# A change to a kernel

A Trainium2 kernel in raw Bass. Each change is traced through the code before it is run; then its result is given, and at the end why.

## The inputs

From the reference program:

~~~python
D_MODEL = 1024
BATCH = 1
SEQ = 512
DEPTH = 2
N_EVEN = (DEPTH + 1) // 2
N_ODD = DEPTH // 2
M_WIDTH = D_MODEL // 2
M_HEADS = 4
M_HEAD_DIM = M_WIDTH // M_HEADS
M_CONV = 4
QKV_BLOCK = 4
M_CHUNK = 64
S_WIDTH = D_MODEL // 2
S_GROUP = 16
S_GROUPS = S_WIDTH // S_GROUP
S_STATE = 64
DT_MIN = 1e-3
DT_MAX = 1e-1
IN_EVEN = 2 * M_WIDTH + S_WIDTH
MIX_EVEN = M_WIDTH + S_WIDTH
H_EXPAND = 128
H_HEADS = D_MODEL // H_EXPAND
H_WIDTH = H_HEADS * H_EXPAND
H_CHUNK = 64
IN_ODD = 4 * H_WIDTH
D_FF = -(-8 * D_MODEL // (3 * 256)) * 256
EPS = 1e-6
GRID_W = 64
CHUNK = 128
Q_BLOCK = 128
N_HEADS = 8
N_KV_HEADS = 2
HEAD_DIM = 64
GQA_GROUP = N_HEADS // N_KV_HEADS
ATTN_WIDTH = N_HEADS * HEAD_DIM
KV_WIDTH = N_KV_HEADS * HEAD_DIM
SG_HEADS = 8
SG_HEAD_DIM = 64
SG_WIDTH = SG_HEADS * SG_HEAD_DIM
MIX_WIDTH = ATTN_WIDTH + SG_WIDTH
IN_WIDTH = ATTN_WIDTH + 2 * KV_WIDTH + 2 * SG_WIDTH
D_FF_2 = 2816
CONV_W = 3
ROPE_THETA = 10000.0
_drawn_inputs = setup_inputs
def setup_inputs(seed=0):
    out = dict(first_inputs(seed))
    for name, value in second_inputs(seed + 1).items():
        if name != "x":
            out[name + "_2"] = value
    return out
def setup_inputs(seed=0):
    import zlib
    import numpy as np
    out = dict(_drawn_inputs(seed))
    spreads = {}
    factors = {'ab_conv_b': 3.871,
     'ab_a_re': 8.0,
     'ab_b_glu': 8.0,
     'c_lb_raw': 7.497,
     'q_norm_g_2': 7.096,
     'k_norm_g_2': 7.112,
     'sg_norm_g_2': 6.507,
     'sg_b_2': 3.343,
     'conv_b_2': 5.971}
    for name, (base, spread) in spreads.items():
        noise = np.random.default_rng([zlib.crc32(name.encode()), seed]).standard_normal(out[name].shape)
        drawn = base * np.exp(spread * noise) if base else spread * noise
        out[name] = __import__('jax').numpy.asarray(drawn.astype(out[name].dtype))
    for name, factor in factors.items():
        out[name] = (out[name] * factor).astype(out[name].dtype)
    return out
~~~

## The kernel

This version passes the check below. Parts that the changes do not touch are left out, as marked.

~~~python
from contextlib import ExitStack, contextmanager
import numpy as np
import concourse.bass as bass
from concourse import mybir
F32 = mybir.dt.float32
F32R = mybir.dt.float32r
ALU = mybir.AluOpType
ACT = mybir.ActivationFunctionType
AX = mybir.AxisListType
P = 128
SEQ = 512
D = 1024
KD = D // P
TT = SEQ // P
D_FF = 2816
KF = D_FF // P
# ... lines 17 to 23 stand in the diff
BY_VECTOR = tuple(u for u in range(UNITS) if u % 5 in (1, 3))
AB_ORDER = (0, 1, 2, 3, 8, 9, 10, 11, 4, 5, 6, 7)
PARTNERS = (4, 0, 1, 2, 3)
# ... lines 27 to 43 left out
GROUPS, GW, STATE = 32, 16, 64
# ... lines 45 to 48 left out
HEAD = 64
# ... lines 50 to 57 left out
def plan_rows():
    at = 0
    for name, count in (("norm", 64), ("attn_norm", 16), ("ffn_norm", 16), ("conv_w", 16), ("conv_b", 4),
                        ("mh_gain", 4), ("skip", 4), ("s5_d", 4),
                        ("b_glu", 4), ("lb_raw", 16), ("c_gain", 8), ("attn_gain", 8), ("sg_gain", 8),
# ... lines 63 to 97 left out
class Count:
    def __init__(self):
        self.seen, self.shift = {}, {}
    def __call__(self, sem, by=1):
        self.seen[sem.name] = self.seen.get(sem.name, 0) + by
        return self.now(sem)
    def now(self, sem):
        value = self.seen.get(sem.name, 0)
        return value if sem.name not in self.shift else self.shift[sem.name] + value
    @contextmanager
    def loop(self, eng, times, per):
        before = dict(self.seen)
# ... lines 110 to 118 left out
def program(nc, a):
    ctx = ExitStack()
    with ctx:
# ... lines 122 to 129 left out
        def sem(name):
            return ctx.enter_context(nc.semaphore(name))
# ... lines 132 to 144 left out
        shifted, ident, ones = lead[:, 0:2 * P], lead[:, P:2 * P], lead[:, 2 * P:3 * P]
# ... lines 146 to 164 left out
        def m(name, shape, kb, dt=F32):
            assert M0 + 1024 * kb + 4 * int(np.prod(shape[1:])) <= M1, name
            return place(name, shape, dt, at=M0 + int(1024 * kb))
# ... lines 168 to 201 left out
        s5_v = place("s5_v", [P, 16, GROUPS])
# ... lines 203 to 257 left out
        mixed = m("mixed", [P, SEQ], 44)
# ... lines 259 to 263 left out
        prob = tmp
        prob_t = [m("prob_t0", [P, TT, SEQ], 64), m("prob_t1", [P, TT, SEQ], 26),
                  hm("prob_t2", [P, TT, SEQ], 0), hm("prob_t3", [P, TT, SEQ], 16)]
        qk_sq = m("qk_sq", [P, 5, SEQ], 72)
        oa_parts = m("oa_parts", [P, 4, 2, SEQ], 72, F32R)
# ... lines 269 to 279 stand in the diff
        head_dev = small[:, 64:64 + 40]
        head_scale = small[:, 152:152 + 40]
        gate_dev = small[:, 104:104 + 32]
        top_score = small[:, 136:140]
        shift = small[:, 140:144]
        total = small[:, 192:208]
        share = small[:, 208:224]
        part_dev = small[:, 224:232]
        part_inv = small[:, 232:240]
        bank = [ctx.enter_context(nc.psum_tensor(f"bank{b}", [P, 512], F32)) for b in range(8)]
        us_dram = nc.dram_tensor("us_dram", [4 * P, STEP, CH], F32, kind="Internal").ap()
        ys_dram = nc.dram_tensor("ys_dram", [4 * P, STEP, CH], F32, kind="Internal").ap()
        bank_free = [sem(f"bank{b}_free") for b in range(8)]
# ... lines 293 to 306 left out
        inv_ready, scale_ready, pool_step, pool_part = (sem(k) for k in ("inv_ready", "scale_ready", "pool_step", "pool_part"))
# ... lines 308 to 319 left out
        qk_squared, qk_in, qk_summed, qk_rooted, qk_inverted, qk_spread, k_turned, q_turned = (
            sem(f"qk_{k}") for k in ("squared", "in", "summed", "rooted", "inverted", "spread", "k", "q"))
        qk_moved = [sem(f"qk_moved{v}") for v in range(2)]
        k_swapped, v_in, v_turned, v_copied = (sem(k) for k in ("k_swapped", "v_in", "v_turned", "v_copied"))
        vv_in, sgw_turned, sgw_copied, vv_turned, vv_copied, vv_summed, vv_rooted, vv_normal, gate_mixed, gated_ready = (
            sem(k) for k in ("vv_in", "sgw_turned", "sgw_copied", "vv_turned", "vv_copied", "vv_summed", "vv_rooted",
                             "vv_normal", "gate_mixed", "gated_ready"))
# ... lines 327 to 335 stand in the diff
            sem(f"lstm_{k}") for k in ("soft_ready", "tops_ready", "stab_ready", "low_row", "column_out", "top_out",
                                       "diag_ready", "weight_ready", "scored", "weighed"))
        num_out, num_in, var_ready, dev_ready, head_scaled, head_turned, skip_ready = (
# ... lines 339 to 342 left out
        out_turned, out_ready, out_copied, out_stored = (sem(f"out_{k}") for k in ("turned", "ready", "copied", "stored"))
# ... lines 344 to 347 left out
        parts = [["ab_in", "ab_glu", "ab_out"], ["ffn1", "ffn2"], ["c_in", "c_out"], ["ffn1", "ffn2"],
# ... lines 349 to 352 left out
        N_SLABS = sum(SIZE[s] for part in parts for s in part)
        def col(name, i=0):
            c = ROWS[name] + i
            return par[:, c:c + 1]
# ... lines 357 to 366 left out
        def load_twice(queue, landed, src, first):
            r, b = first % P, first // P
            for h in range(2):
                queue.dma_start(rows[r:r + src.shape[0], b, HEAD * h:HEAD * h + HEAD], src).then_inc(landed, 16)
# ... lines 371 to 373 left out
        def _(sp):
# ... lines 375 to 399 left out
            def pairs(w, v, at):
# ... lines 401 to 455 left out
            def ffn(i):
                pairs(a["ffn_w1"][i], a["ffn_w3"][i], 0)
# ... lines 458 to 463 left out
            def conv_ffn(i):
                pairs(a["w_up_2"][i], a["w_up_2"][i], D_FF)
# ... lines 466 to 476 left out
        def _(pool):
            n = Count()
            load_rows(pool, gains_in, a["norm_g"].rearrange("l j (k p) -> (l j k) p", p=P), ROWS["norm"])
            def add_squares(sq, ring=KD):
                n(sq_ready, 1)
                for k in range(1, KD - 1):
                    pool.wait_ge(sq_ready, n(sq_ready))
                    if k > 1:
                        pool.wait_ge(pool_step, n(pool_step))
# ... lines 486 to 507 stand in the diff
                pool.wait_ge(top_ready, n(top_ready))
                nc.gpsimd.tensor_scalar(shift[:, c:c + 1], top_score[:, c:c + 1], -1.0, head_scale[:, k:k + 1],
                                        ALU.mult, ALU.mult).then_inc(max_ready, 1)
            pool.wait_ge(raw_full[RING - 1], 16)
            for key, name in (("attn_norm_g_2", "attn_norm"), ("ffn_norm_g_2", "ffn_norm"), ("ab_conv_b", "conv_b"),
                              ("ab_mh_gain", "mh_gain"), ("ab_skip", "skip"), ("ab_d", "s5_d"), ("ab_b_glu", "b_glu"),
                              ("c_lb_raw", "lb_raw"), ("c_g_gain", "c_gain"), ("attn_out_g_2", "attn_gain"),
# ... lines 515 to 544 left out
            for i in range(2):
# ... lines 546 to 550 left out
                for h in range(8):
                    pool.dma_start(sgb[HEAD * (h % 2):HEAD * (h % 2) + HEAD, h // 2],
                                   a["sg_b_2"][i, h].partition_broadcast(HEAD)).then_inc(late_in, 16)
                pool.wait_ge(qk_in, i + 1)
                for place_, j in enumerate(PARTNERS):
                    moved = qk_moved[place_ % 2]
                    if place_ >= 2:
                        pool.wait_ge(moved, n.now(moved))
                    if place_ == 4:
                        pool.wait_ge(q_roped, 4 * i + 1)
                    for r in range(8):
                        to, at_ = (P // 8) * r, (P // 8) * (r ^ 1)
# ... lines 563 to 579 stand in the diff
            n = Count()
            at = {"slab": 0, "bank": 0}
            def take(b):
                pe.wait_ge(bank_free[b], n(bank_free[b]))
                return bank[b]
            def product(hi, lo, slabs, tiles, last=None, halfway=None, turn_at=KD // 2, each=None):
                for _ in range(tiles):
                    out = take(at["bank"] % RING)
                    kt = 0
                    for many in slabs:
                        s = at["slab"] % RING
                        pe.wait_ge(lo_done, n(lo_done))
                        for k in range(many):
                            if last and kt == sum(slabs) - 1:
                                pe.wait_ge(*last)
# ... lines 595 to 608 left out
            def products(hi, lo, slabs, tiles, last=None):
                times = tiles // RING
                per = [(lo_done, RING * len(slabs))] + [(bank_free[b], 1) for b in range(RING)]
                if times == 1:
                    product(hi, lo, slabs, RING, last)
                    return
                with n.loop(pe, times, per):
                    product(hi, lo, slabs, RING, last)
                at["slab"] += (times - 1) * RING * len(slabs)
                at["bank"] += (times - 1) * RING
            def spin(out, times):
                for _ in range(times):
                    nc.tensor.matmul(out[:, 0:P], ident, ident, start=True, stop=True)
            def open_group(hi, lo, highs=None, spins=0):
# ... lines 623 to 627 left out
                def part(k, first, last):
# ... lines 629 to 684 left out
            for t in range(TT + 1):
# ... lines 686 to 691 left out
                if t == 1:
                    pe.wait_ge(gains_in, 16 * row_dmas[gains_in])
                    nc.tensor.transpose(take(7)[:, 0:GAINS], rows[0:GAINS, 0], ident[0:GAINS, 0:GAINS]).then_inc(gains_turned, 1)
# ... lines 695 to 717 left out
            def turn_rows():
# ... lines 719 to 721 left out
                for b in range(ROW_BLOCKS):
                    r, c = block_rows(b), P * (b % 4)
                    nc.tensor.transpose(outs[b // 4][:, c:c + r], rows[0:r, b], ident[0:r, 0:r]).then_inc(par_turned, 1)
            def project():
# ... lines 726 to 729 left out
                nc.tensor.transpose(take(3)[:, 0:2 * GROUPS], s5_rows[:], ident[0:2 * GROUPS, 0:2 * GROUPS]).then_inc(s5_rows_turned, 1)
# ... lines 731 to 852 left out
            def tops(h):
                out = take(TOP_BANKS[h])
                nc.tensor.matmul(out[:], ident[0:M_HEADS, h:h + 1].to_broadcast([M_HEADS, P]), rowv[:, 3], start=True, stop=True).then_inc(top_out, 1)
# ... lines 856 to 1011 left out
            def gated(i):
# ... lines 1013 to 1044 left out
                for t in range(TT):
                    out = take(4 + t)
                    for f in range(4):
                        mm = nc.tensor.transpose(out[:, f * P:(f + 1) * P], vva[:, f, t * P:(t + 1) * P], ident)
# ... lines 1049 to 1058 left out
                def mix(j):
# ... lines 1060 to 1063 left out
                    for t in range(TT):
                        for hh in range(2):
                            mm = nc.tensor.matmul(out[HEAD * hh:HEAD * hh + HEAD, t * P:(t + 1) * P],
                                                  vv_tok[:, t, (2 * j + hh) * HEAD:(2 * j + hh + 1) * HEAD],
                                                  sgw_t[:, 2 * j + hh], start=True, stop=True)
# ... lines 1069 to 1076 left out
                def values(j, t):
                    b = VALUE_BANKS[i][j % 2]
# ... lines 1079 to 1082 left out
                    q = slice(t * P, (t + 1) * P)
                    for s in range(TT):
                        for h in (2 * j, 2 * j + 1):
                            r = HEAD * (h % 2)
                            mm = nc.tensor.matmul(out[r:r + HEAD, q], v_tok[:, s, HEAD * (h // 4):HEAD * (h // 4) + HEAD],
                                                  prob_t[h % 4][:, s, q], start=(s == 0), stop=(s == TT - 1))
                    if t == TT - 1:
                        mm.then_inc(head_done, 1)
                def turn_values():
                    out = take(5)
                    pe.wait_ge(v_in, n(v_in))
# ... lines 1094 to 1117 stand in the diff
                    if u == 1:
                        turn_values()
                    j, piece = (u - TT - 1) // (2 * TT), (u - TT - 1) % (2 * TT)
                    if j == 3:
                        values(3, piece)
                    elif j >= 0 and piece % 2:
# ... lines 1124 to 1132 stand in the diff
                first = at["bank"]
                def half(out, s, k0, k, hi, lo):
                    for w, v in ((w_hi, hi), (w_lo, hi), (w_hi, lo)):
# ... lines 1136 to 1141 left out
                for k in range(4):
                    pe.wait_ge(ua_split, n(ua_split))
# ... lines 1144 to 1148 left out
                pe.wait_ge(ua_summed, n(ua_summed))
                pe.wait_ge(oa_summed, n(oa_summed))
                for v, term in enumerate((ua_sum, oa_sum)):
# ... lines 1152 to 1155 left out
                for k in range(4):
                    pe.wait_ge(oa_split, n(oa_split))
                    for out, s in zip(outs, slots):
                        mm = half(out, s, 0, k, oa_hi, oa_lo)
                        if k == 3:
                            mm.then_inc(slab_done, 1)
                    if k == 1:
                        spreads = take(7), take((first + GROUP) % RING)
                        pe.wait_ge(inv_ready, n(inv_ready))
                        for v, out in enumerate(spreads):
                            for t in range(TT):
                                mm = nc.tensor.transpose(out[:, t * P:(t + 1) * P],
                                                         part_inv[:, TT * v + t:TT * v + t + 1].to_broadcast([P, P]), ident)
                        mm.then_inc(scale_ready, 1)
                for m_ in range(GROUP, KD):
# ... lines 1171 to 1173 left out
                    for k in range(4):
                        half(out, s, 0, k, oa_hi, oa_lo)
# ... lines 1176 to 1188 left out
            pe.wait_ge(x_ready, KD * (1 + len(parts)))
# ... lines 1190 to 1196 left out
        def _(act):
            n = Count()
            at = {"split": 0, "bank": 0}
            def split():
                if at["split"] < N_SLABS:
                    s = at["split"] % RING
                    act.wait_ge(raw_full[s], n(raw_full[s], 16))
                    nc.scalar.activation(w_hi[:, s], w_raw[:, s], ACT.Copy).then_inc(hi_done, 1)
# ... lines 1205 to 1223 left out
            def keep(k):
                act.wait_ge(x_raw_turned, k + 1)
                nc.scalar.activation(x[:, k], bank[k][:], ACT.Copy).then_inc(x_ready, 1)
                act.drain().then_inc(bank_free[k], 1)
            def high_of_normal(k):
                act.wait_ge(x_hat_turned, k + 1)
                nc.scalar.activation(h_hi[:, k], bank[4 + k % 4][:], ACT.Copy, scale=col("norm", k)).then_inc(h_high, 1)
# ... lines 1231 to 1237 left out
            def leave(y, sq, slabs, gain):
                first = at["bank"]
                load_root()
                for k in range(KD):
# ... lines 1242 to 1245 left out
                    nc.scalar.activation(sq[:, k], bank[b][:], ACT.Square).then_inc(sq_ready, 1)
                    if k < KD - 1:
                        split()
                    nc.scalar.activation(y[:, k], bank[b][:], ACT.Copy, scale=col("norm", gain + k)).then_inc(bank_free[b], 1)
# ... lines 1250 to 1256 left out
            def project():
                v = [s5_v[:, i] for i in range(16)]
                def main_in(t):
                    slab()
                    b = turned_bank()
                    nc.scalar.activation(xm[:, t], bank[b][:], ACT.Copy).then_inc(bank_free[b], 1)
# ... lines 1263 to 1302 left out
                for i in range(GROUPS // 4):
                    act.wait_ge(prep["pe_to_scalar"], n(prep["pe_to_scalar"]))
                    nc.scalar.activation(s5_in[:, 4 * i:4 * i + 4], bank[4 + i % 4][:].rearrange("p (g w) -> p g w", g=4),
                                         ACT.Copy).then_inc(bank_free[4 + i % 4], 1)
# ... lines 1307 to 1313 left out
                for j in range(STEP):
                    act.wait_ge(prep["pe_to_scalar"], n(prep["pe_to_scalar"]))
                    nc.scalar.activation(s5_conv[:, :, j], bank[5 + j % 3][:].rearrange("p (g w) -> p g w", g=GROUPS),
                                         ACT.Copy).then_inc(bank_free[5 + j % 3], 1)
# ... lines 1318 to 1327 left out
            def s5_core():
                for i in range(4):
                    act.wait_ge(s5["pe_to_scalar"], n(s5["pe_to_scalar"]))
                    nc.scalar.activation(s5_state[:, i], bank[4 + i][:].rearrange("p (g c) -> p g c", g=8),
                                         ACT.Copy).then_inc(s5["scalar_to_pe"], 1)
                for t in (2, 3):
                    gate_in(t)
                for i in range(4):
                    act.wait_ge(s5["pe_to_scalar"], n(s5["pe_to_scalar"]))
                    nc.scalar.activation(ys_step[:, 8 * i:8 * i + 8], bank[i][:].rearrange("p (g c) -> p g c", g=8),
                                         ACT.Copy).then_inc(bank_free[i], 1)
                act.drain().then_inc(ys_ready, 1)
            def lstm_gates():
# ... lines 1341 to 1347 left out
                nc.scalar.activation(r[3], r[2], ACT.Exp, scale=-1.0).then_inc(scalar_step, 1)
# ... lines 1349 to 1352 left out
            def s5_gelu():
# ... lines 1354 to 1360 left out
                for k in range(4):
# ... lines 1362 to 1364 left out
                    nc.scalar.activation(h_hi[:, k], ys[:, k], ACT.Copy).then_inc(mix_high, 1)
            def s5_glu():
                def gated_high(t):
                    act.wait_ge(mix_in, n(mix_in))
                    nc.scalar.activation(h_hi[:, 4 + t], gated_ys[:, t], ACT.Copy).then_inc(mix_high, 1)
                nc.scalar.activation(warm[:], eps[:], ACT.Sigmoid)
                for t in range(4):
                    b = GLU_BANKS[t]
                    act.wait_ge(slab_done, n(slab_done))
                    nc.scalar.activation(gate[:, t], bank[b][:], ACT.Sigmoid, bias=col("b_glu", t)).then_inc(bank_free[b], 1)
# ... lines 1375 to 1379 left out
            def lstm_heads():
# ... lines 1381 to 1406 left out
                def high(h):
                    act.wait_ge(mix_in, n(mix_in))
                    nc.scalar.activation(h_hi[:, h], lstm_v[:, h % 2], ACT.Copy).then_inc(mix_high, 1)
# ... lines 1410 to 1412 left out
                nc.scalar.activation(rowv[:, 5], rowv[:, 4], ACT.Exp, scale=-1.0).then_inc(low_row, 1)
# ... lines 1414 to 1418 left out
                for k in range(2):
                    nc.scalar.activation(xc[:, k], xc[:, k], ACT.Copy, scale=col("skip", k)).then_inc(skip_ready, 1)
                root(0)
                for k in range(2, 4):
                    nc.scalar.activation(xc[:, k], xc[:, k], ACT.Copy, scale=col("skip", k)).then_inc(skip_ready, 1)
# ... lines 1424 to 1447 left out
            def enter(gain):
                for k in range(KD):
                    act.wait_ge(x_ready, n(x_ready))
                    nc.scalar.activation(h_hi[:, k], x[:, k], ACT.Copy, scale=col(gain[0], gain[1] + k)).then_inc(h_high, 1)
                    nc.scalar.activation(sq_in[:, k], x[:, k], ACT.Square).then_inc(sq_ready, 1)
# ... lines 1453 to 1464 left out
            def c():
# ... lines 1466 to 1473 left out
                def turn(gemm, mixer):
                    if gemm:
                        sigmoid(0)
                    if mixer:
                        act.wait_ge(hgrn["pe_to_scalar"], n(hgrn["pe_to_scalar"]))
                        nc.scalar.activation(c_it[:].rearrange("p t w -> p (t w)"), bank[4][:], ACT.Copy).then_inc(bank_free[4], 1)
                        act.wait_ge(hgrn["pe_to_scalar"], n(hgrn["pe_to_scalar"]))
                        nc.scalar.activation(c_kt[:].rearrange("p t w -> p (t w)"), bank[7][:], ACT.Copy).then_inc(bank_free[7], 1)
# ... lines 1482 to 1485 left out
                    if mixer:
                        act.wait_ge(hgrn["pe_to_scalar"], n(hgrn["pe_to_scalar"]))
                        nc.scalar.activation(c_o[:], bank[5][:], ACT.Square).then_inc(hgrn["scalar_to_pe"], 1)
                    if gemm:
# ... lines 1490 to 1494 left out
                        nc.scalar.activation(tmp[:, 1], c_d[:], ACT.Exp, scale=-1.0).then_inc(hgrn["scalar_to_vector"], 1)
                        slab()
                    if mixer:
                        act.wait_ge(hgrn["pe_to_scalar"], n(hgrn["pe_to_scalar"]))
                        nc.scalar.activation(tmp[:, 2], bank[6][:], ACT.Ln, bias=eps[:, 0:1], scale=1.0 / P).then_inc(scalar_step, 1)
                        act.wait_ge(scalar_step, n(scalar_step))
                        nc.scalar.activation(tmp[:, 2], tmp[:, 2], ACT.Exp, scale=-0.5).then_inc(hgrn["scalar_to_vector"], 1)
# ... lines 1502 to 1510 left out
            def gated(i):
                if i == 0:
                    enter(("attn_norm", 0))
                for t in IN_ORDER:
# ... lines 1515 to 1524 left out
                    if t < 5:
                        nc.scalar.activation(qk_sq[:, t], bank[b][:], ACT.Square).then_inc(qk_squared, 1)
                        nc.scalar.activation(qa[:, t], bank[b][:], ACT.Copy, scale=col("q_norm" if t < 4 else "k_norm", i))\
# ... lines 1528 to 1533 left out
                    for j in {12: (0, 1), 13: (2,), 6: (3,)}.get(t, ()):
                        act.wait_ge(q_roped, n(q_roped))
                        for hh in range(2):
                            r = slice(HEAD * hh, HEAD * hh + HEAD)
                            nc.scalar.activation(q_parts[r, 2 * j + hh], qa[r, j], ACT.Copy).then_inc(q_high, 1)
                    if t == 13:
                        act.drain().then_inc(vv_in, 1)
                    if t == 6:
                        for v in range(2):
                            act.wait_ge(sgw_turned, n(sgw_turned))
                            nc.scalar.activation(sgw_t[:, 4 * v:4 * v + 4].rearrange("p h w -> p (h w)"), bank[6 + v][:],
                                                 ACT.Copy).then_inc(bank_free[6 + v], 1)
                        act.drain().then_inc(sgw_copied, 1)
                    if t == 7:
                        for v in range(TT):
                            act.wait_ge(vv_turned, n(vv_turned))
                            nc.scalar.activation(prob_t[0][:, v], bank[4 + v][:], ACT.Square)
                            nc.scalar.activation(vv_tok[:, v], bank[4 + v][:], ACT.Copy).then_inc(bank_free[4 + v], 1)
                        act.drain().then_inc(vv_copied, 1)
                    if t == 9:
                        act.wait_ge(vv_summed, n(vv_summed))
                        nc.scalar.activation(gate_dev, gate_dev, ACT.Sqrt, bias=eps[:, 0:1], scale=1.0 / HEAD).then_inc(vv_rooted, 1)
                def exps(u):
                    c = 2 * (5 * (u % TT) + u // TT // 2) + u // TT % 2
                    if u >= 4:
                        act.wait_ge(prob_turned, UNITS * i + u - 3)
                    act.wait_ge(max_ready, n(max_ready))
                    at_ = u % (4 * TT)
                    b = SCORE_BANKS[i][u % 3]
                    nc.scalar.activation(prob[:, u % 4], bank[b][:], ACT.Exp, bias=shift[:, u % 4:u % 4 + 1],
                                         scale=head_scale[:, c:c + 1], accum_out=total[:, at_:at_ + 1]).then_inc(exp_ready, 1)
                    if u >= UNITS - LOOK:
                        act.drain().then_inc(bank_free[b], 1)
                def gated_high(j):
# ... lines 1568 to 1575 stand in the diff
                for u in range(UNITS):
                    if u + 2 < UNITS:
                        exps(u + 2)
                    h, t = u // TT, u % TT
                    if u not in BY_VECTOR:
                        act.wait_ge(prob_turned, UNITS * i + u + 1)
                        nc.scalar.activation(prob_t[h % 4][:, :, t * P:(t + 1) * P],
                                             bank[6 + u % 2][:].rearrange("p (s w) -> p s w", s=TT),
                                             ACT.Copy).then_inc(bank_free[6 + u % 2], 1)
                        act.drain().then_inc(copied_by_scalar, 1)
                    if u == 1:
                        act.wait_ge(v_turned, n(v_turned))
                        nc.scalar.activation(v_tok[:].rearrange("p t w -> p (t w)"), bank[5][:], ACT.Copy).then_inc(bank_free[5], 1)
# ... lines 1589 to 1596 stand in the diff
                nc.scalar.activation(part_dev, bank[7][:, 0:2 * TT], ACT.Sqrt, bias=eps[:, 0:1], scale=1.0 / (4 * P))\
                    .then_inc(std_ready, 1)
                stay(1, ("ffn_norm", 8 * i), sq_w)
            def stay(slabs, gain, sq, ring=KD):
                if slabs > 1:
                    load_root()
                for k in range(KD):
# ... lines 1604 to 1607 left out
                    nc.scalar.activation(h_hi[:, k], x[:, k], ACT.Copy, scale=col(gain[0], gain[1] + k)).then_inc(h_high, 1)
                    if k >= ring:
                        act.wait_ge(pool_step, n.now(pool_step) + max(1, k - ring))
                    nc.scalar.activation(sq[:, k % ring], x[:, k], ACT.Square).then_inc(sq_ready, 1)
                at["bank"] += KD
                deviation()
            def conv_ffn(i):
                first = at["bank"]
                base = i * 8 * KF
                def body(j):
                    for p in range(2):
                        for v in range(2):
# ... lines 1620 to 1622 left out
                            nc.scalar.activation(tmp[:, 2 * p + v], bank[(first + 2 * p + v) % RING][:], ACT.Identity,
                                                 scale=col_at("up_conv", k + 2 * KF), bias=col_at("up_conv", k + 6 * KF))\
# ... lines 1625 to 1631 left out
                else:
                    def last(_):
                        for _ in range(RING * 3):
                            slab()
                    turns(2, RING * 3, last)
                    at["bank"] += KD
            for v, key in enumerate(("ab_a_re", "ab_a_im")):
                for h in range(2):
                    act.dma_start(s5_rows[GROUPS * v:GROUPS * v + GROUPS, HEAD * h:HEAD * h + HEAD], a[key][0]).then_inc(s5_rows_in, 16)
# ... lines 1641 to 1643 left out
            for t in range(TT):
                act.wait_ge(x_in[t], 16)
                nc.scalar.activation(x_sq[:], x_tok[:, t], ACT.Square, accum_out=x_ssq[:, t:t + 1]).then_inc(scalar_step, 1)
# ... lines 1647 to 1663 left out
            for t in range(TT):
                b = 5 + 2 * t % 4
                act.wait_ge(out_turned, n(out_turned, 2))
                nc.scalar.activation(out_tok[:, t, 512:1024], bank[b][:], ACT.Copy).then_inc(bank_free[b], 1)
                act.drain().then_inc(out_copied, 1)
        @block.vector
        def _(dve):
            n = Count()
            at = {"split": 0, "bank": 0}
            def split():
                if at["split"] < N_SLABS:
                    s = at["split"] % RING
                    dve.wait_ge(hi_done, n(hi_done))
                    nc.vector.tensor_tensor(w_lo[:, s], w_raw[:, s], w_hi[:, s].bitcast(F32), ALU.subtract).then_inc(lo_done, 1)
# ... lines 1678 to 1689 left out
            def step(ins):
                ins.then_inc(vector_step, 1)
                n(vector_step)
            def settle(s=vector_step):
                dve.wait_ge(s, n.now(s))
            def own(ins, s):
                ins.then_inc(s, 1)
                n(s)
            def flag(s):
                dve.drain().then_inc(s, 1)
# ... lines 1700 to 1708 left out
            def inverse():
                dve.wait_ge(std_ready, n(std_ready))
                nc.vector.reciprocal(inv[:], dev[:]).then_inc(inv_ready, 1)
# ... lines 1712 to 1763 left out
            def s5_prepare():
# ... lines 1765 to 1838 left out
                for m_ in (1, 2, 4):
                    def last(t):
# ... lines 1841 to 2019 left out
            def lstm_heads():
# ... lines 2021 to 2063 left out
                def scale(h):
# ... lines 2065 to 2071 left out
                def head_out(h):
                    v, b = lstm_v[:, h % 2], TURN_BANKS[h]
                    dve.wait_ge(head_turned, n(head_turned))
                    dve.wait_ge(skip_ready, h + 1)
                    stt(v, bank[b][:], col("mh_gain", h), xc[:, h], ALU.mult, ALU.add)
                    flag(bank_free[b])
                    own(nc.vector.tensor_tensor(v, v, zs[:, h], ALU.mult), mix_in)
                def head_low(h):
                    dve.wait_ge(mix_high, n(mix_high))
                    own(nc.vector.tensor_tensor(h_lo[:, h], lstm_v[:, h % 2], h_hi[:, h].bitcast(F32), ALU.subtract), h_ready)
# ... lines 2082 to 2163 left out
            def ffn(i):
                first = at["bank"]
                def body(j, before=None):
                    for p in range(2):
# ... lines 2168 to 2171 left out
                        dve.wait_ge(slab_done, n.now(slab_done))
# ... lines 2173 to 2176 left out
                        dve.wait_ge(slab_done, n.now(slab_done))
# ... lines 2178 to 2194 left out
            def c():
# ... lines 2196 to 2201 left out
                def scale_bank(t):
                    dve.wait_ge(slab_done, n.now(slab_done))
                    own(nc.vector.tensor_tensor(bank_of[t][:], bank_of[t][:], inv_all, ALU.mult), bank_scaled)
                def turn(gemm, mixer, before=None):
# ... lines 2206 to 2237 left out
                    if gemm is not None:
# ... lines 2239 to 2261 left out
                        dve.wait_ge(slab_done, n.now(slab_done))
# ... lines 2263 to 2289 left out
            def gated(i):
# ... lines 2291 to 2297 left out
                def low_of_q(j):
                    dve.wait_ge(q_high, n(q_high, 2))
# ... lines 2300 to 2312 left out
                for place_, j in enumerate(PARTNERS):
# ... lines 2314 to 2319 left out
                    if j < 4:
                        own(nc.vector.tensor_tensor(qa[:, j], qa[:, j], a_, ALU.add), q_roped)
                    else:
                        tt(qa[:, j], qa[:, j], a_, ALU.add)
                    if j == 1:
# ... lines 2325 to 2327 left out
                        own(nc.vector.tensor_tensor(qa[:, 4], qa[:, 4], bank[4][:], ALU.mult), k_turned)
# ... lines 2329 to 2344 left out
                for t in range(TT):
                    step(nc.vector.tensor_reduce(gate_dev[:, 8 * t:8 * t + 8], prob_t[0][:, t].rearrange("p (h d) -> p h d", h=8),
# ... lines 2347 to 2350 left out
                def gate_inverse():
                    dve.wait_ge(vv_rooted, n(vv_rooted))
                    settle()
                    step(nc.vector.reciprocal(gate_dev, gate_dev))
                def gate_normal(t):
                    settle()
                    tt(vv_tok[:, t].rearrange("p (h d) -> p h d", h=8), vv_tok[:, t].rearrange("p (h d) -> p h d", h=8),
                       gate_dev[:, 8 * t:8 * t + 8].unsqueeze(2).to_broadcast([P, 8, HEAD]), ALU.mult)
                    if t == TT - 1:
                        flag(vv_normal)
                def last_tile():
                    dve.wait_ge(slab_done, n(slab_done))
                    b = at["bank"] % RING
                    own(nc.vector.tensor_tensor(va[:], bank[b][:], inv_all, ALU.mult), v_in)
                    flag(bank_free[b])
                    at["bank"] += 1
                def maxima(u):
# ... lines 2368 to 2393 stand in the diff
                                                       ALU.mult, ALU.subtract), ua_split)
                for u in range(LOOK):
                    maxima(u)
# ... lines 2397 to 2403 stand in the diff
                        own(nc.vector.tensor_copy(prob_t[h % 4][:, :, t * P:(t + 1) * P],
                                                  bank[6 + u % 2][:].rearrange("p (s w) -> p s w", s=TT)), copied_by_vector)
                        flag(bank_free[6 + u % 2])
                    if u + LOOK < UNITS:
                        maxima(u + LOOK)
                    if u + 1 < TT:
# ... lines 2410 to 2417 stand in the diff
                        stt(mixed[:].rearrange("p (c w) -> p c w", c=TT), bank[5][:].rearrange("p (c w) -> p c w", c=TT),
                            col("sg_norm", 4 * i + j), sgb[:, j].unsqueeze(1).to_broadcast([P, TT, P]), ALU.mult, ALU.add)
                        settle()
                        flag(bank_free[5])
# ... lines 2422 to 2438 stand in the diff
                spare = (first + GROUP) % RING
                dve.wait_ge(std_ready, n(std_ready))
                nc.vector.reciprocal(part_inv, part_dev).then_inc(inv_ready, 1)
                flag(bank_free[7])
                dve.wait_ge(scale_ready, n(scale_ready))
                step(nc.vector.tensor_copy(inv_ua[:], bank[7][:]))
                step(nc.vector.tensor_copy(inv_oa[:], bank[spare][:]))
# ... lines 2446 to 2450 left out
                for k in range(KD):
# ... lines 2452 to 2461 left out
                    own(nc.vector.tensor_tensor(x[:, k], x[:, k], t0, ALU.add), x_ready)
# ... lines 2463 to 2469 left out
            def add_result(slabs, gain):
# ... lines 2471 to 2473 left out
                for k in range(KD):
# ... lines 2475 to 2477 left out
                    own(nc.vector.tensor_tensor(x[:, k], x[:, k], bank[b][:], ALU.add), x_ready)
# ... lines 2479 to 2487 left out
            def conv_ffn(i):
                first = at["bank"]
                base = i * 8 * KF
                def body(j, before=None):
                    for p in range(2):
                        for v in range(2):
# ... lines 2494 to 2499 left out
                            dve.wait_ge(slab_done, n.now(slab_done))
# ... lines 2501 to 2506 left out
                            ins = nc.vector.scalar_tensor_tensor(c_[:, 0:SEQ - 1], bank[b][:, 1:SEQ],
                                                                 col_at("up_conv", k + 4 * KF), c_[:, 0:SEQ - 1], ALU.mult, ALU.add)
                            if v == 0:
                                ins.then_inc(dve_for_act, 1)
# ... lines 2511 to 2586 left out
~~~

## The check

Each version is built for the chip and then run in the instruction-level simulator with its race detector on. The run must end, and the outputs must be finite and agree with the reference within bounds. A version can fail by a data race, a semaphore race, a deadlock, NaN or inf, wrong values, a read of memory that it has not written, or a refusal by the build. The simulator fills memory that was never written with NaN and refuses most reads of bytes that still belong to an earlier tile.

## Change 1, to the kernel above

~~~diff
--- before.py
+++ after.py
@@ -17,7 +17,7 @@
 EPS = 1e-6
 UNITS = 8 * TT
 MIX_AT = (4, 6, 8, 10)
-SHARE_AT = (12, 20, 28)
+HEAD_AT = (12, 20, 28)
 SCORE_BANKS = ((2, 3, 4), (0, 1, 4))
 VALUE_BANKS = ((0, 1), (2, 3))
 LOOK = 3
@@ -269,11 +269,11 @@
         oa_hi, oa_lo = oa_parts[:, :, 0], oa_parts[:, :, 1]
         ua_hi = m("ua_hi", [P, 4, SEQ], 0, F32R)
         ua_lo = m("ua_lo", [P, 4, SEQ], 8, F32R)
-        oa = m("oa", [P, SEQ], 16)
+        oa_sq = m("oa_sq", [P, SEQ], 16)
+        diag = s5_v[:].rearrange("p v g -> p (v g)").rearrange("p (b q) -> p b q", b=4)
         ua_sum = sq_sum
         oa_sum = m("oa_sum", [P, SEQ], 46)
         part_sq = m("part_sq", [P, SEQ], 54)
-        share_all = mixed
         inv_ua = m("inv_ua", [P, SEQ], 48)
         inv_oa = m("inv_oa", [P, SEQ], 50)
         sq_w = m("sq_w", [P, KD, SEQ], 18)
@@ -327,9 +327,9 @@
         score_ready, top_ready, max_ready, exp_ready, prob_turned, head_done = (
             sem(k) for k in ("score_ready", "top_ready", "max_ready", "exp_ready", "prob_turned", "head_done"))
         copied_by_scalar, copied_by_vector = sem("prob_copied_by_scalar"), sem("prob_copied_by_vector")
-        q_roped, q_high, share_ready, share_spread = (sem(k) for k in ("q_roped", "q_high", "share_ready", "share_spread"))
-        ua_high, ua_split, ua_summed, oa_ready, oa_high, oa_split, oa_squared, oa_summed = (
-            sem(k) for k in ("ua_high", "ua_split", "ua_summed", "oa_ready", "oa_high", "oa_split", "oa_squared", "oa_summed"))
+        q_roped, q_high, share_ready, diag_made, oa_added = (sem(k) for k in ("q_roped", "q_high", "share_ready", "diag_made", "oa_added"))
+        ua_high, ua_split, ua_summed, oa_high, oa_split, oa_squared, oa_summed = (
+            sem(k) for k in ("ua_high", "ua_split", "ua_summed", "oa_high", "oa_split", "oa_squared", "oa_summed"))
         laid_out, conv_done, xc_ready, value_out, gates_out, proj_out, proj_in = (
             sem(f"lstm_{k}") for k in ("laid_out", "conv_done", "xc_ready", "value_out", "gates_out", "proj_out", "proj_in"))
         soft_ready, tops_ready, stab_ready, low_row, column_out, top_out, diag_ready, weight_ready, scored, weighed = (
@@ -486,22 +486,32 @@
                     nc.gpsimd.tensor_tensor(sq_sum[:], sq[:, 0] if k == 1 else sq_sum[:], sq[:, k % ring], ALU.add)\
                         .then_inc(pool_step if k < KD - 2 else sum_ready, 1)
                 n(sq_ready, 1)
-            def add_parts(ready, parts, total, summed, squared=None):
+            def add_parts(ready, parts, total, summed):
                 for j, part in enumerate(parts):
                     pool.wait_ge(ready, n(ready))
                     square = total if j == 0 else part_sq
                     ins = nc.gpsimd.tensor_tensor(square[:], part, part, ALU.mult)
-                    done = squared or pool_part
-                    ins.then_inc(done, 1)
-                    n(done)
+                    ins.then_inc(pool_part, 1)
+                    n(pool_part)
                     if j:
-                        pool.wait_ge(done, n.now(done))
+                        pool.wait_ge(pool_part, n.now(pool_part))
                         last = nc.gpsimd.tensor_tensor(total[:], total[:], part_sq[:], ALU.add)
                         if j == len(parts) - 1:
                             last.then_inc(summed, 1)
                         else:
                             last.then_inc(pool_part, 1)
                             pool.wait_ge(pool_part, n(pool_part))
+                    yield
+            def share_diagonal(u):
+                pool.wait_ge(share_ready, n(share_ready))
+                at_ = u % (4 * TT)
+                nc.gpsimd.tensor_scalar(diag[:, u % 4], ident, share[:, at_:at_ + 1], None, ALU.mult).then_inc(diag_made, 1)
+            def add_heads():
+                for j in range(4):
+                    pool.wait_ge(oa_squared, n(oa_squared))
+                    if j:
+                        last = nc.gpsimd.tensor_tensor(oa_sum[:], oa_sum[:], oa_sq[:], ALU.add)
+                        last.then_inc(oa_summed if j == 3 else oa_added, 1)
                     yield
             def negated_top(u):
                 c, k = u % 4, 2 * (5 * (u % TT) + u // TT // 2) + u // TT % 2
@@ -563,17 +573,20 @@
                         pool.dma_start(tmp[to:to + P // 8, place_ % 4], qa[at_:at_ + P // 8, j]).then_inc(moved, 16)
                     n(moved, 16 * 8)
                 gates = add_parts(gated_ready, [ua[:, j] for j in range(4)], ua_sum, ua_summed)
-                pairs = add_parts(oa_ready, [oa[:]] * 4, oa_sum, oa_summed, oa_squared)
+                heads = add_heads()
                 for u in range(LOOK):
                     negated_top(u)
+                share_diagonal(0)
                 for u in range(UNITS):
+                    if u + 1 < UNITS:
+                        share_diagonal(u + 1)
                     if u + LOOK < UNITS:
                         negated_top(u + LOOK)
                     if u - 1 in MIX_AT:
                         next(gates)
-                    if u - 2 in SHARE_AT:
-                        next(pairs)
-                next(pairs)
+                    if u - 1 in HEAD_AT:
+                        next(heads)
+                next(heads)
                 add_squares(sq_w)
         @block.tensor
         def _(pe):
@@ -1094,24 +1107,16 @@
                     for t in range(TT):
                         mm = nc.tensor.transpose(out[:, t * P:(t + 1) * P], va[:, t * P:(t + 1) * P], ident)
                     mm.then_inc(v_turned, 1)
-                def spread_share(j):
-                    out = take(5)
-                    pe.wait_ge(share_ready, n(share_ready))
-                    for t in range(TT):
-                        for hh in range(2):
-                            c = 8 * (j % 2) + TT * hh + t
-                            mm = nc.tensor.matmul(out[HEAD * hh:HEAD * hh + HEAD, t * P:(t + 1) * P],
-                                                  share[:, c:c + 1].to_broadcast([P, HEAD]), ident, start=True, stop=True)
-                    mm.then_inc(share_spread, 1)
                 pe.wait_ge(q_turned, n(q_turned))
                 for u in range(LOOK):
                     scores(u)
                 product(h_hi, h_lo, [KD], 1)
                 for u in range(UNITS):
                     out = take(6 + u % 2)
-                    pe.wait_ge(exp_ready, n(exp_ready))
+                    pe.wait_ge(diag_made, n(diag_made))
                     for s in range(TT):
-                        mm = nc.tensor.transpose(out[:, s * P:(s + 1) * P], prob[:, u % 4, s * P:(s + 1) * P], ident)
+                        mm = nc.tensor.matmul(out[:, s * P:(s + 1) * P], prob[:, u % 4, s * P:(s + 1) * P], diag[:, u % 4],
+                                              start=True, stop=True)
                     mm.then_inc(prob_turned, 1)
                     if u + LOOK < UNITS:
                         scores(u + LOOK)
@@ -1124,9 +1129,6 @@
                         values(j, piece // 2)
                     if u in MIX_AT:
                         mix(MIX_AT.index(u))
-                    if u in SHARE_AT:
-                        spread_share(SHARE_AT.index(u))
-                spread_share(3)
                 values(3, TT - 1)
                 merge()
             def merge():
@@ -1568,8 +1570,12 @@
                     act.wait_ge(gated_ready, n(gated_ready))
                     nc.scalar.activation(ua_hi[:, j], ua[:, j], ACT.Copy, scale=col("sg_gain", 4 * i + j)).then_inc(ua_high, 1)
                 def head_high(j):
-                    act.wait_ge(oa_ready, n(oa_ready))
-                    nc.scalar.activation(oa_hi[:, j], oa[:], ACT.Copy, scale=col("attn_gain", 4 * i + j)).then_inc(oa_high, 1)
+                    b = VALUE_BANKS[i][j % 2]
+                    act.wait_ge(head_done, n(head_done))
+                    nc.scalar.activation(oa_hi[:, j], bank[b][:], ACT.Copy, scale=col("attn_gain", 4 * i + j)).then_inc(oa_high, 1)
+                    if j > 1:
+                        act.wait_ge(oa_added, n(oa_added))
+                    nc.scalar.activation(oa_sq[:] if j else oa_sum[:], bank[b][:], ACT.Square).then_inc(oa_squared, 1)
                 exps(0)
                 slab()
                 exps(1)
@@ -1589,8 +1595,8 @@
                         act.drain().then_inc(v_copied, 1)
                     if u - 3 in MIX_AT:
                         gated_high(MIX_AT.index(u - 3))
-                    if u - 2 in SHARE_AT:
-                        head_high(SHARE_AT.index(u - 2))
+                    if u - 1 in HEAD_AT:
+                        head_high(HEAD_AT.index(u - 1))
                 load_root()
                 head_high(3)
                 act.wait_ge(stat_ready, n(stat_ready))
@@ -2368,26 +2374,17 @@
                     c = u % 4
                     dve.wait_ge(score_ready, n(score_ready))
                     own(nc.vector.tensor_reduce(top_score[:, c:c + 1], bank[SCORE_BANKS[i][u % 3]][:], AX.X, ALU.max), top_ready)
-                def shares(j):
-                    b = slice(8 * (j % 2), 8 * (j % 2) + 8)
-                    dve.wait_ge(exp_ready, UNITS * i + 2 * TT * (j + 1))
-                    own(nc.vector.reciprocal(share[:, b], total[:, b]), share_ready)
-                def keep_share(j):
-                    dve.wait_ge(share_spread, n(share_spread))
-                    step(nc.vector.tensor_copy(share_all[:], bank[5][:]))
-                    flag(bank_free[5])
-                def head_out(j):
-                    dve.wait_ge(head_done, n(head_done))
-                    if j:
-                        dve.wait_ge(oa_squared, n(oa_squared))
-                    settle()
-                    b = VALUE_BANKS[i][j % 2]
-                    own(nc.vector.tensor_tensor(oa[:], bank[b][:], share_all[:], ALU.mult), oa_ready)
-                    flag(bank_free[b])
+                def shares(u):
+                    at_ = u % (4 * TT)
+                    dve.wait_ge(exp_ready, n(exp_ready))
+                    own(nc.vector.reciprocal(share[:, at_:at_ + 1], total[:, at_:at_ + 1]), share_ready)
                 def head_low(j):
                     dve.wait_ge(oa_high, n(oa_high))
-                    own(nc.vector.scalar_tensor_tensor(oa_lo[:, j], oa[:], col("attn_gain", 4 * i + j), oa_hi[:, j].bitcast(F32),
-                                                       ALU.mult, ALU.subtract), oa_split)
+                    dve.wait_ge(oa_squared, n(oa_squared))
+                    b = VALUE_BANKS[i][j % 2]
+                    own(nc.vector.scalar_tensor_tensor(oa_lo[:, j], bank[b][:], col("attn_gain", 4 * i + j),
+                                                       oa_hi[:, j].bitcast(F32), ALU.mult, ALU.subtract), oa_split)
+                    flag(bank_free[b])
                 def gated_low(j):
                     dve.wait_ge(ua_high, n(ua_high))
                     own(nc.vector.scalar_tensor_tensor(ua_lo[:, j], ua[:, j], col("sg_gain", 4 * i + j), ua_hi[:, j].bitcast(F32),
@@ -2397,7 +2394,10 @@
                 gate_inverse()
                 gate_normal(0)
                 last_tile()
+                shares(0)
                 for u in range(UNITS):
+                    if u + 1 < UNITS:
+                        shares(u + 1)
                     if u in BY_VECTOR:
                         h, t = u // TT, u % TT
                         dve.wait_ge(prob_turned, UNITS * i + u + 1)
@@ -2410,8 +2410,6 @@
                         gate_normal(u + 1)
                     if u == MIX_AT[-1] + 6:
                         split()
-                    if u + 2 in SHARE_AT:
-                        shares(SHARE_AT.index(u + 2))
                     if u - 1 in MIX_AT:
                         j = MIX_AT.index(u - 1)
                         dve.wait_ge(gate_mixed, n(gate_mixed))
@@ -2422,17 +2420,9 @@
                         own(nc.vector.tensor_tensor(ua[:, j], ua[:, j], mixed[:], ALU.mult), gated_ready)
                     if u - 5 in MIX_AT:
                         gated_low(MIX_AT.index(u - 5))
-                    if u - 1 in SHARE_AT:
-                        keep_share(SHARE_AT.index(u - 1))
-                    if u - 2 in SHARE_AT:
-                        head_out(SHARE_AT.index(u - 2))
-                    if u - 3 in SHARE_AT:
-                        head_low(SHARE_AT.index(u - 3))
-                shares(3)
-                keep_share(3)
-                head_out(3)
+                    if u - 2 in HEAD_AT:
+                        head_low(HEAD_AT.index(u - 2))
                 head_low(3)
-                n(oa_squared)
                 add_merged(("ffn_norm", 8 * i))
             def add_merged(gain):
                 first = at["bank"]
~~~

### Trace

1. The hunks, in order.
- `SHARE_AT` is renamed `HEAD_AT`, still (12, 20, 28).
- `oa` becomes `oa_sq` at 16 KiB; `diag` is a [P, 4, 128] view of `s5_v`; `share_all` goes.
- Semaphores: `diag_made` and `oa_added` are new; `share_spread` and `oa_ready` go.
- Pool: `add_parts` loses `squared`; `share_diagonal` writes `diag[:, u % 4]`; `add_heads` adds `oa_sq` into `oa_sum`; the loop calls change.
- PE: `spread_share` (bank 5) goes; the `prob` transposes become matmuls with `diag` into banks 6 and 7, waiting on `diag_made`.
- ScalarE: `head_high` reads the value bank twice, writing `oa_hi` and `oa_sq` or `oa_sum`, at u = 13, 21, 29 and after the loop.
- VectorE: `shares(u)` takes one column per unit; `keep_share` and `head_out` go; `head_low` reads the value bank and frees it, at u = 14, 22, 30 and after the loop.

2. Shapes and values. `s5_v` is [P, 16, 32] = 512 columns, so each `diag[:, b]` is [128, 128]. The matmul gives out[key, q] = sum over p of prob[p, key] · diag[p, q] = prob[q, key] · share[q], the normalised transposed probabilities. Each of the four matmuls has `start=True, stop=True` on its own 128 columns and none accumulates. The Trainium skill, PSUM — Partial Sum Buffer, states that `first_mm` clears bits and leaves data, so earlier columns survive. `shares(u)` and `exps(u)` both index `u % 16`. The value banks therefore hold what `oa` held. `s5_v` is the S5 name in `project`; Pool writes each `diag` slot under that tensor before PE reads it. Later uses of `s5_v` are left out.

3. Legality. Pool touches `ident`, `share`, `diag`, `oa_sum`, `oa_sq`, all SBUF. `scalar_tensor_tensor` has one PSUM tensor input, `bank[b]`. Both matmul operands are plain tiles; the dtype lines of `tmp` and `place` are left out. No space grows.

4. Counts per layer i. `exp_ready`: 32 increments, `shares(0)` plus 31 waits. `share_ready` and `diag_made`: 32 and 32. `oa_squared`: 4 increments, 4 waits on Pool, 4 on VectorE, which explains the removed `n(oa_squared)`. `oa_added`: increments at j = 1, 2, waits at j = 2, 3. Bank 5 loses four `take(5)` and four `flag(bank_free[5])`. Each value bank keeps one free per head pair. All balance.

5. Does PE still read `prob` after it is written? `exps(u)` → `exp_ready` → `shares(u)` → `share_ready` → `share_diagonal(u)` → `diag_made` → matmul u. The chain carries it. Reuse of `diag[:, u % 4]`: `exps(u)` waits `prob_turned >= u - 3`, meaning matmuls of unit u−4 are complete, and `share_diagonal(u)` follows `exps(u)`. For u = 4 the wait is 1, for u = 31 it is 28. `total` and `share` slots repeat every 16 units: `exps(16)` waits `prob_turned >= 13`, beyond `shares(0)` and `share_diagonal(0)`. Both reuses are ordered.

6. Can the longer chain form a cycle? VectorE trip u waits for `exps(u + 1)`, which needs `negated_top(u + 1)`. Pool issues that in trip u−2, behind `share_diagonal(u - 1)`, which needs `shares(u - 1)` from VectorE trip u−2. `maxima(u + 1)` is also in trip u−2. ScalarE issues `exps(u + 1)` at the start of trip u−1, waiting on PE unit u−3. Every edge points back. At the start, `exps(1)` stands behind `slab()`, and `shares(0)` behind `last_tile()`; the product needs no diagonal. The body of `slab` is left out.

7. Score banks. For u < 29 no `bank_free` is sent; `scores(u + 3)` overwrites the bank of unit u after `pe.wait_ge(diag_made, ...)`, which follows both `exps(u)` and, through `max_ready`, `maxima(u)`. The replaced wait is at least as strong.

8. Timing of the heads. With TT = 4, j = (u − 5) // 8, and t = 3 runs at piece 7: u = 12, 20, 28. So `head_done` for j = 0 comes in PE trip 12. ScalarE waits for it at the end of trip 13, having issued exps up to 15; of the diagonals PE trip 12 needs only `diag` 12. Pool trip 13 waits `oa_squared` after `share_diagonal(14)`; ScalarE trip 13, besides `head_done`, needs `prob_turned >= 12`, `negated_top(15)` from Pool trip 12 and `gated_ready` from VectorE trip 11. VectorE trip 14 waits on the same ScalarE trip. For j = 2 the first `values` is u = 22, taking bank `VALUE_BANKS[i][0]`, freed at u = 14. For j = 3, u = 29 takes the bank freed at u = 22; pieces 0, 1, 2 run at u = 29, 30, 31 and t = 3 after the loop. No wait is unmet.

9. PSUM collision on the value bank: ScalarE's Copy and Square both end before VectorE reads, through `oa_high` and `oa_squared`; the free follows a drain. One engine at a time holds the bank.

10. `oa_sum` and `oa_sq` on Pool. j = 0: ScalarE writes `oa_sum`, `oa_squared` = 1. j = 1: ScalarE writes `oa_sq`, Pool waits 2 and adds, `oa_added` = 1. j = 2: ScalarE waits `oa_added >= 1`, writes, Pool waits 3. The second add reads `oa_sum` from the first; Pool has no direct wait, but add 1 → `oa_added` → Square → `oa_squared` → add 2 orders it. j = 3 matches with 2 and 4. In layer 1, j = 1 has no `oa_added` wait; the last add of layer 0 reaches PE through `oa_summed`, and ScalarE follows PE by `head_done`.

11. Aliases with new writers. `oa_sum` covers 46–48 KiB, clear of `mixed` (44–46) and `inv_ua` (48). It is now written by ScalarE after `head_done`; `oa_sq` at 16–18 likewise, first at u = 21. `oa_hi` lies at 72 KiB over `qk_sq`, whose readers precede the scores. `oa_hi[:, j]` and `oa_lo[:, j]` are separate slices. Earlier owners of 16 and 46 KiB are left out; the old writers also came after `head_done`.

12. Removed waits. `head_out` held a `settle()`; `keep_share` wrote `mixed`, which now has only the mix code, with its own `settle()`. `take(7)` in `merge` is unaffected. `shares(u)` reads only ScalarE output. On Pool, `share_diagonal` and `negated_top` share no written bytes: `shift` is columns 140–144, `share` 208–224.

13. Semaphore ambiguity. `diag_made`, `oa_added`, `share_ready` and `oa_squared` each have one incrementing engine, and each wait is on a running count. `oa_added` increments are serialised by step 10.

14. Weighing. No printed line yields a race, cycle or wrong value. The riskiest new accesses are the reuse of `diag[:, u % 4]`, closed by `act.wait_ge(prob_turned, UNITS * i + u - 3)`, and the rewrite of `oa_sq`, closed by `act.wait_ge(oa_added, n(oa_added))`. The fp32 product with a diagonal should be near exact. The forecast is a pass.

Verdict before the run: it passes the check (chance of passing: 77 in 100).

### Result

The version passed the check. It also gave the right result on a Trainium2 chip.

## Why change 1 passed

A near version failed with a data race:

~~~text
PsumBankConflict: PSUM bank conflict (core 0): DVE READ(bank0) and the earlier Activation READ(bank0) both use PSUM bank 0, partitions 0-31, and nothing orders them: the earlier instruction is Activation instruction #742 and engine DVE is only synchronized with Activation instructions through #741.
Prior Instruction I-9578 : ACT Activation out=[dt.float32@oa_sum_158_set:[[512, 128], [1, 512]]] in=[dt.float32@bank0_set:[[512, 128], [1, 512]], 0, 1, 0] func=ActivationFunctionType.Square  update:S[oa_squared]++1
[cut]
~~~

From that version to this one:

~~~diff
--- before.py
+++ after.py
@@ -2381,8 +2381,8 @@
                 def head_low(j):
                     dve.wait_ge(oa_high, n(oa_high))
+                    dve.wait_ge(oa_squared, n(oa_squared))
                     b = VALUE_BANKS[i][j % 2]
                     own(nc.vector.scalar_tensor_tensor(oa_lo[:, j], bank[b][:], col("attn_gain", 4 * i + j),
                                                        oa_hi[:, j].bitcast(F32), ALU.mult, ALU.subtract), oa_split)
-                    dve.wait_ge(oa_squared, n(oa_squared))
                     flag(bank_free[b])
                 def gated_low(j):
~~~

The change gives the value bank two reading engines. In `head_high`, ScalarE reads `bank[b][:]` twice: the Copy into `oa_hi` increments `oa_high`, and the Square into `oa_sum` or `oa_sq` increments `oa_squared`. In `head_low`, VectorE reads the same bank. The deciding rule is in the Trainium skill, PSUM — Partial Sum Buffer: two different engines on one bank and quadrant at once collide, two reads included, and the readers mostly get wrong data. The message applies the same rule.

The line that keeps it right is `dve.wait_ge(oa_squared, n(oa_squared))` standing before the `scalar_tensor_tensor`. In the near version it stood after the read and guarded only `flag(bank_free[b])`. The read then waited on `oa_high` alone, which covers the Copy but not the Square behind it. The message shows that gap: I-9578 is the Square writing `oa_sum` from `bank0`, so j = 0 with `VALUE_BANKS[0][0]` = 0, and DVE is synchronized through #741 while the Square is #742. Instruction #741 is likely the Copy, and the DVE read likely that of `head_low(0)`. No chip run of the near version is shown. The version that passed also gave the right result on a chip.

The trace in hindsight. Step 9 decided it: both ScalarE reads end before VectorE reads, through `oa_high` and `oa_squared`. Step 14 left this access out of its riskiest two, though the near version broke there. Step 14's "No printed line yields a race, cycle or wrong value" is borne out by the pass, and the recount of steps 4, 5, 8 and 10 holds. Steps 2, 3, 6 and 11 rested on left-out lines (later uses of `s5_v`, dtypes, `slab`, earlier owners of 16 and 46 KiB), and step 14 guessed the precision. The pass settles these for the check's inputs: no refusal, no cycle, no alias race, values within bounds.

To carry over. When a change makes ScalarE and VectorE both read one PSUM bank, list every access of the first engine and check that the second engine's wait on the last of them stands before its own read, not merely before the bank is freed; two reads also collide.
